# A change to a kernel

A Trainium2 kernel in raw Bass. Each change is traced through the code before it is run; then its result is given, and at the end why.

## The inputs

From the reference program:

~~~python
D_MODEL = 1024
BATCH = 1
SEQ = 512
DEPTH = 2
DEC_BATCH = 8
DEC_SEQ = 1
PAST_LEN = 2048
PAGE_SIZE = 128
N_A_LAYERS = DEPTH // 2
N_B_LAYERS = DEPTH - N_A_LAYERS
GROUP_CH = 16
N_GROUPS = D_MODEL // GROUP_CH
STATE_P = 64
DT_MIN = 0.001
DT_MAX = 0.1
N_HEADS = 16
HEAD_NOPE = 64
HEAD_ROPE = 32
HEAD_V = 64
KV_RANK = 256
Q_RANK = 384
ROPE_BASE = 10000.0
Q_BLOCK = 128
D_FF = 2816
FFN_RES = 0.5
EPS = 1e-6
NEG_BIG = -1e30
kernel_name = "yoco_s5_mla_macaron_step"
~~~

The reference program's inputs, by name, type and shape:

~~~text
x_prompt: float32 [1, 512, 1024]
x_sample: float32 [8, 1, 1024]
state_s5_re: float32 [1, 8, 64, 64]
state_s5_im: float32 [1, 8, 64, 64]
cache_ckv: float32 [160, 128, 256]
cache_kpe: float32 [160, 128, 32]
page_table: int32 [8, 16]
ffn_norm: float32 [2, 2, 1024]
ffn_w_gate: float32 [2, 2, 1024, 2816]
ffn_w_up: float32 [2, 2, 1024, 2816]
ffn_w_down: float32 [2, 2, 2816, 1024]
mix_norm: float32 [2, 1024]
s5_a_re: float32 [1, 64, 64]
s5_a_im: float32 [1, 64, 64]
s5_log_dt: float32 [1, 64]
s5_b_re: float32 [1, 64, 64, 16]
s5_b_im: float32 [1, 64, 64, 16]
s5_c_re: float32 [1, 64, 16, 64]
s5_c_im: float32 [1, 64, 16, 64]
s5_d: float32 [1, 1024]
s5_w_glu_v: float32 [1, 1024, 1024]
s5_w_glu_g: float32 [1, 1024, 1024]
mla_w_dq: float32 [1, 1024, 384]
mla_q_norm: float32 [1, 384]
mla_w_uq: float32 [1, 384, 16, 96]
mla_qn_norm: float32 [1, 64]
mla_qr_norm: float32 [1, 32]
mla_w_o: float32 [1, 1024, 1024]
kv_in_norm: float32 [1024]
kv_w_dkv: float32 [1024, 288]
kv_c_norm: float32 [256]
kv_kpe_norm: float32 [32]
kv_w_uk: float32 [256, 16, 64]
kv_w_uv: float32 [256, 16, 64]
~~~

## The kernel

This version passes the check below. Parts that the changes do not touch are left out, as marked.

~~~python
import math
from contextlib import ExitStack
import numpy as np
import concourse.bass as bass
from concourse import mybir
F32 = mybir.dt.float32
F32R = mybir.dt.float32r
I32 = mybir.dt.int32
BF16 = mybir.dt.bfloat16
ALU = mybir.AluOpType
ACT = mybir.ActivationFunctionType
AX = mybir.AxisListType
P = 128
D = 1024
KD = D // P
# ... lines 16 to 25 left out
GC = 16
NS = 64
L = 8
# ... lines 29 to 36 left out
DQ = DN + DR
# ... lines 38 to 41 left out
QT = QR // P
PAST = 2048
PAGE = 128
NPG = PAST // PAGE
NPOOL = 160
SP_PG = 9
N_SP, N_POOL = 2 * SP_PG - 1, 2 * (NPG - SP_PG) + 1
# ... lines 49 to 85 left out
def constants():
# ... lines 87 to 100 left out
    for h in range(2):
        c[:, C_PAR + h] = (q // GC) % 2 == h
# ... lines 103 to 109 left out
    c[:NG, C_GRP:C_ALL] = np.arange(NG)[:, None] == np.arange(D)[None, :] // GC
# ... lines 111 to 151 left out
class Chain:
    def __init__(self, eng, sem):
        self.eng, self.sem, self.n = eng, sem, 0
    def __call__(self, ins):
        self.n = self.n + 1
        ins.then_inc(self.sem, 1)
        self.eng.wait_ge(self.sem, self.n)
def yoco_step(nc, inp, out):
# ... lines 160 to 163 left out
    with ctx:
        def take(scope, *tensors):
            return [scope.enter_context(nc.sbuf_tensor(*t)) for t in tensors]
        def sem(name):
            return ctx.enter_context(nc.semaphore(name))
        with ExitStack() as end:
            yo, yso = take(end, ("yo", [P, 4, D], F32), ("yso", [NB, D], F32))
        with ExitStack() as s:
            ctc, = take(s, ("ctc", [P, 2, NPAIR, L, GC], F32))
# ... lines 173 to 184 left out
        with ExitStack() as s:
# ... lines 186 to 192 left out
            with ExitStack() as a:
                u, xs, sn, wba = take(
                    a, ("u", [P, KD, TOK], F32), ("xs", [P, 2, NPAIR, NBK, NB8 + 1], F32),
                    ("sn", [P, 2, NPAIR, NB], F32), ("wba", [P, 2, L, P], F32))
        with ExitStack() as s:
            kt, ct, ct0, wb2, stmp, mu = take(
                s, ("kt", [P, 2, L, P], F32), ("ct", [P, 2, L, 2, P], F32), ("ct0", [P, 2, KD, P], F32),
# ... lines 200 to 230 left out
        ps = ctx.enter_context(nc.psum_tensor("ps", [P, 8, 512], F32))
# ... lines 232 to 236 left out
        s0r = sn[:, :, :, :].rearrange("p r n b -> p (r n b)").rearrange("p (j m) -> p j m", j=4)
        c0 = cT[:, :, :].rearrange("p r t -> p (r t)")[:, 0:2 * NPAIR * GC].rearrange("p (r n c) -> p r n c", r=2, n=NPAIR)
        be1 = cst[:, C_COS:C_COS + KD * P].rearrange("p (t m) -> p t m", t=KD)
        be = (be0[:, :, :], be1)
        ktc = sq[:, :, :].rearrange("p a t -> p (a t)")[:, 0:KD * P].rearrange("p (t j c) -> p t j c", t=KD, j=L)
        kfree = kpT[:, 0:512]
        s0 = tb[:, 1, 0:2 * NPAIR * NB].rearrange("p (r n b) -> p r n b", r=2, n=NPAIR)
        mu2 = rstc[:, 0:2 * 4 * NPAIR].rearrange("p (k w n) -> p k w n", k=2, w=4)
        xsf = rbc[0:2 * NPAIR, 0:P]
        ysa, ysb = (rbc[:, P * (1 + i):P * (1 + i) + KD * NB].rearrange("p (t b) -> p t b", t=KD) for i in range(2))
        bnat = tmpc[:, 0].rearrange("p r (n c) -> p r n c", c=GC)
        lam, lam_l, fac = prm(8, 2), prm(2, 2), prm(10, 2)
        lam_r, lam_i, fac_r, fac_i = (prm(8 + i) for i in range(4))
        hfirst = (h0[:, 0:HF, :], h0[:, HF:2 * HF, :])
        def wb(k):
            return wb2[:, :, :] if k % 3 == 2 else wba[:, k % 3]
        def plane(j):
            return bp[:, :, j, :, :].rearrange("p t r s -> p r t s")
        uv = cb[2][:, :, :].rearrange("p g r -> p (g r)")[:, 0:RT * NH * DV].rearrange("p (t m) -> p t m", t=RT)
        pb = ta[:, 0, 0:KB]
        pbT = ta[:, 1, 0:NQ * P].rearrange("p (m q) -> p m q", m=NQ)
        kbT = tb[:, 0, 0:4 * P].rearrange("p (g k) -> p g k", g=4)
        of = sq[:, 0, 0:NH // 2 * NB].rearrange("p (i b) -> p i b", b=NB)
        olat = sq[:, 1, 0:RT * NB * NH].rearrange("p (r b h) -> p r b h", r=RT, b=NB)
        ident = cst[:, C_ID:C_ID + P]
        cosT, sinT = cst[:, C_COS:C_COS + TOK], cst[:, C_SIN:C_SIN + TOK]
        w_in = [sem("w_in0"), sem("w_in1")]
        w_hi, w_lo, w_used = sem("w_hi"), sem("w_lo"), sem("w_used")
        x_in = [sem(f"x_in{j}") for j in range(5)]
        c_in, g_in, p_in, g_zero, filled = sem("c_in"), sem("g_in"), sem("p_in"), sem("g_zero"), sem("filled")
        id_in, gf_in, x_free = sem("ident_in"), sem("ffn_gain_in"), sem("x_free")
        g_tr, g_rdy, x_tr, x_upd, sq_rdy, ss_done = (sem(n) for n in ("g_tr", "g_rdy", "x_tr", "x_upd", "sq_rdy", "ss_done"))
        std_rdy, rstd_rdy, rb_rdy = sem("std_rdy"), sem("rstd_rdy"), sem("rb_rdy")
        xn_rdy, xh_rdy, xl_rdy = sem("xn_rdy"), sem("xh_rdy"), sem("xl_rdy")
        f_sig, f_g, f_u, f_t, f_h, f_hi, f_lo, g_sig = (sem(n) for n in ("f_sig", "f_g", "f_u", "f_t", "f_h", "f_hi", "f_lo", "g_sig"))
        m_zero, d_o2, t_in = sem("mla_zero"), sem("dec_o_head"), sem("trig_in")
        dch, ach, gch = sem("dch"), sem("ach"), sem("gch")
        pa, pd = sem("par_act"), sem("par_dve")
        s_in, s_s0, s_tr, s_u, s_z, s_w, s_e, s_ls, s_bb, s_bp, s_ctc, s_sb = (sem("s5_" + n) for n in (
            "in", "state_in", "tr", "u", "param_sb", "prepared", "param_ps", "lam_cols", "bb", "bp", "c_powers", "copied"))
        s_wb, s_x, s_xe, s_sc, s_sn, s_tp, s_ct, s_yp, s_ysp, s_y1, s_y2 = (sem("s5_" + n) for n in (
            "wb", "x", "x_sb", "scan", "sample", "taps_used", "ct", "y_ps", "ys_ps", "y", "y_sq"))
        s_kd, s_y3, s_y4, s_q5, s_q6, s_q7, s_fp, s_fe, s_fo = (sem("s5_" + n) for n in (
            "taps_d", "y_arg", "y_sig", "ys_out", "ys_hi", "ys_lo", "fin_ps", "fin", "fin_out"))
        k_ev, k_n, k_rot, k_rdy, k_ch, k_cl, k_op, k_oe, k_out = (sem("kv_" + n) for n in (
            "copied", "norm", "rot", "rdy", "hi", "lo", "out_ps", "out_sb", "out"))
        q_c, q_p, q_ev, q_ss, q_sd, q_rs, q_rb, q_ro, q_rot, q_rdy = (sem("q_" + n) for n in (
            "down", "tile", "copied", "ss", "std", "roots", "rb", "roped", "rot", "rdy"))
        l_in, l_tr, l_ev, l_q, l_qe, l_pe, l_s, l_rdy = (sem("lat_" + n) for n in (
            "in", "tr", "ev", "q", "q_sb", "qpe", "snew", "rdy"))
# ... lines 287 to 296 stand in the diff
        SQ = {"load": 0, "ffn00": 8, "glu": 16, "ffn01": 24, "c": 32, "kp": 34, "ffn10": 35, "dq": 43, "wo": 46}
        HID = {"ffn00": 0, "ffn01": NF, "ffn10": 2 * NF, "ffn11": 3 * NF}
        NORM = {"ffn00": 1, "s5": 2, "ffn01": 3, "kv": 4, "ckv": 5, "mla": 6, "ffn11": 7}
        GEN = {"ffn00": 0, "glu": 8, "ffn01": 16, "kv": 24, "ffn10": 32, "mla": 40, "ffn11": XQ + QT}
        GAIN = {"ffn00": G_FFN[0][0], "s5": G_MIX[0], "ffn01": G_FFN[0][1], "kv": G_KV, "ffn10": G_FFN[1][0],
                "mla": G_MIX[1], "ffn11": G_FFN[1][1]}
        NEXT = {"ffn01": "kv", "ffn10": "mla"}
        XN = {"glu": 0}
        XF = {"glu": 0, "kv": KD - 1, "wo": 2 * (KD - 1)}
        LAYER = {"ffn00": (0, 0), "ffn01": (0, 1), "ffn10": (1, 0), "ffn11": (1, 1)}
        KV = at["kv"]
        DQ0, UQ0, PR0, WO0 = at["dq"], at["uq"], at["quad"], at["wo"]
        def halves(ap):
            return ap.rearrange("p (h t) -> p h t", h=2)
        def banks(b, rows=P):
            return ps[0:rows, b:b + 2, 0:HALF]
        def pieces(cuts, size=QTR):
            got = []
            for t in range(-(-TOK // size)):
                a, e = t * size, min(t * size + size, TOK)
                for n, (lo, hi) in enumerate(cuts):
                    if max(a, lo) < min(e, hi):
                        got.append((t, max(a, lo), min(e, hi), n, max(a, lo) - lo))
            return got
        HALVES, SPLIT = pieces([(0, HALF), (HALF, TOK)]), pieces([(0, SEQ), (SEQ, TOK)])
        DEC = slice(HP * (NQ - 1), P)
        ROOT_ROWS, ROOT_COLS, DEC_RB, DEC_Q = 2, NH // 4 + 1, 1, NH // 4 + 1
        root_p, root_m = (sd[:, P * j:P * j + P].rearrange("p (t h) -> p t h", t=NQ) for j in range(2))
        def q_part(i):
            g, m = i // 3, (2, 0, 1)[i % 3]
            return g, m, NH // 2 + g if m == 2 else 2 * g + m
        def query_cols(par):
            def part(first, width, at_):
                def of_(buf, as_read=False):
                    rows = buf[par][:, 0:QT * 4 * DQ].rearrange("p (k m) -> p k m", k=QT)
                    if as_read:
                        return rows.rearrange("p k (h d) -> p k h d", d=DQ)[:, :, :, first:first + width]
                    return rows[:, :, at_:at_ + 4 * width].rearrange("p k (h d) -> p k h d", d=width)
                return of_
            def rotary(b):
                def of_(buf, as_read=False):
                    rows = buf[par][:, 0:QT * 4 * DQ].rearrange("p (k m) -> p k m", k=QT)
                    if as_read:
                        return rows.rearrange("p k (a b d) -> p k a b d", a=2, b=2)[:, :, :, b, DN:DQ]
                    return rows[:, :, 4 * DN + 2 * b * DR:4 * DN + 2 * (b + 1) * DR].rearrange("p k (a d) -> p k a d", a=2)
                return of_
            return part(0, DN, 0), rotary(0), rotary(1)
# ... lines 344 to 421 left out
        def _(sp):
# ... lines 423 to 430 left out
            def ffn(name):
                b, (l, h) = at[name], LAYER[name]
                par = b % 2
                gate = inp["ffn_w_gate"][l, h].rearrange("(k p) f -> p k f", p=P)
                up = inp["ffn_w_up"][l, h].rearrange("(k p) f -> p k f", p=P)
                down = inp["ffn_w_down"][l, h].rearrange("(k p) f -> p k f", p=P)
                def stage1(f, n):
                    load(n, par, gate[:, :, bass.ds(f * P, P)], KD)
                    load(n + 1, 1 - par, up[:, :, bass.ds(f * P, P)], KD)
                if name == "ffn00":
                    load_x(0)
                    load_x(1)
                    load(0, 0, gate[:, :, 0:P], KD)
                    load_x(2)
                    load_x(3)
                    load(1, 1, up[:, :, 0:P], KD)
                    stage1(1, 2)
                    for r, nm_ in enumerate(("re", "im")):
                        sp.dma_start(bnat[:, r], inp[f"s5_b_{nm_}"][0].rearrange("(n h) p c -> (h p) n c", h=2)).then_inc(s_in, 16)
                        sp.dma_start(plane(7)[:, r], inp[f"s5_c_{nm_}"][0].rearrange("(t g) c p -> (g c) t p", g=8)).then_inc(s_in, 16)
                    for half in range(2):
                        with sp.Fori(HF * half + 2 * (half == 0), HF * (half + 1)) as f:
                            stage1(f, f * 2 + half * KD)
                        for d in range(KD):
                            n = 2 * HF * (half + 1) + half * KD + d
                            load(n, n % 2, down[:, half * HF:half * HF + HF, d * P:d * P + P], HF)
                    return
                stage1(0, b)
                with sp.Fori(1, NF) as f:
                    stage1(f, f * 2 + b)
                with sp.Fori(0, KD) as d:
                    for half in range(2):
                        load(d * 2 + (b + 2 * NF + half), (b + half) % 2, down[:, half * HF:half * HF + HF, bass.ds(d * P, P)], HF)
            ffn("ffn00")
            b = at["glu"]
            gv = inp["s5_w_glu_v"][0].rearrange("(k p) f -> p k f", p=P)
            gg = inp["s5_w_glu_g"][0].rearrange("(k p) f -> p k f", p=P)
            load(b, b % 2, gv[:, :, 0:P], KD)
            load(b + 1, (b + 1) % 2, gg[:, :, 0:P], KD)
            sp.wait_ge(w_used, at["glu"])
            for r, nm_ in enumerate(("re", "im")):
                for j in range(2):
                    sp.dma_start(s0r[:, 2 * r + j, :], inp[f"state_s5_{nm_}"][0, 4 * j:4 * j + 4].rearrange(
                        "b (n h) p -> (b n) (h p)", h=2)).then_inc(s_s0, 16)
            sp.wait_ge(s_ct, 1)
            sp.wait_ge(s_kd, 1)
# ... lines 477 to 483 stand in the diff
                load(d * 2 + b, b % 2, gv[:, :, bass.ds(d * P, P)], KD)
                load(d * 2 + (b + 1), (b + 1) % 2, gg[:, :, bass.ds(d * P, P)], KD)
            ffn("ffn01")
            dkv = inp["kv_w_dkv"].rearrange("(k p) f -> p k f", p=P)
            for j in range(RT):
                load(KV + j, (KV + j) % 2, dkv[:, :, j * P:j * P + P], KD)
            sp.wait_ge(w_lo, KV + 1)
            for j in range(4):
                sp.dma_start(raw[(KV + 2) % 2][:, 0:KD * P].rearrange("p (k r m) -> p k r m", k=KD, r=4)[:, :, j, :],
                             dkv[:, :, R:R + DR]).then_inc(w_in[(KV + 2) % 2], 16)
            ffn("ffn10")
            dq = inp["mla_w_dq"][0].rearrange("(k p) f -> p k f", p=P)
            for j in range(QT):
                load(DQ0 + j, (DQ0 + j) % 2, dq[:, :, j * P:j * P + P], KD)
            uq = inp["mla_w_uq"][0].rearrange("(k p) h d -> p k (h d)", p=P)
            for j in range(2):
                load(UQ0 + j, (UQ0 + j) % 2, uq[:, :, j * 4 * DQ:(j + 1) * 4 * DQ], QT, 4 * DQ)
            sp.wait_ge(w_used, DQ0)
            sp.dma_start(uk[:, :, :], inp["kv_w_uk"].rearrange("(t p) h d -> p t (h d)", p=P)).then_inc(l_in, 16)
            for j in range(2, NH // 4):
                load(UQ0 + j, (UQ0 + j) % 2, uq[:, :, j * 4 * DQ:(j + 1) * 4 * DQ], QT, 4 * DQ)
            ukd = inp["kv_w_uk"].rearrange("(t p) h d -> p t (h d)", p=P)
            uvd = inp["kv_w_uv"].rearrange("(t p) h d -> p t (h d)", p=P)
            def load_quad(q):
                n, par = PR0 + q, (PR0 + q) % 2
                sp.wait_ge(w_lo, n - 1)
                for o, src in ((0, ukd), (2 * RT, uvd)):
                    sp.dma_start(raw[par][:, o * P:(o + 2 * RT) * P].rearrange("p (t m) -> p t m", t=RT),
                                 src[:, :, 2 * q * P:2 * (q + 1) * P]).then_inc(w_in[par], 16)
            wo = inp["mla_w_o"][0].rearrange("(k p) f -> p k f", p=P)
            load_quad(0)
            load_quad(1)
            def nope_rows(i):
                for h in range(2):
                    sp.dma_start(qs[0:DN, 2 * (i % 2) + h, :], qq[DN * h:DN * h + DN, i, 0:SEQ]).then_inc(a_qs[i % 2], 16)
            def rope_rows(i):
                sp.wait_ge(q_rdy, i // 2 + 1)
                for h in range(2):
                    r0 = DN * h + DR * (i % 2)
                    sp.dma_start(qs[DN:DQ, 2 * (i % 2) + h, :], qq[r0:r0 + DR, NH // 2 + i // 2, 0:SEQ]).then_inc(a_qs[i % 2], 16)
            number, pages = page_loader(sp, d_in, range(SP_PG), range(SP_PG - 1))
            sp.wait_ge(q_ev, NQT)
            nope_rows(0)
            sp.wait_ge(q_ss, NQT)
            for j in range(4):
                sp.dma_start(kk[DN:DQ, j, :], kpT[DN:DQ, 0:SEQ]).then_inc(a_kp, 16)
# ... lines 530 to 561 left out
        def _(act):
# ... lines 563 to 717 left out
            def c_columns():
                act.wait_ge(s_e, 3)
                act.wait_ge(s_w, W_LAM)
                for h in range(2):
                    for r in range(2):
                        src = ps[0:NS, 4 + 2 * r:6 + 2 * r, :].rearrange("p b (n h c) -> p (b n) h c", h=2, c=GC)
# ... lines 724 to 736 left out
                for h in range(2):
                    last = run(wb(k)[:, :, h * NS:h * NS + NS], bp[:, t, :, r, :], ACT.Copy, scale=cst[:, C_PAR + h:C_PAR + h + 1])
                last.then_inc(s_wb, 1)
            def chunk_inputs(t):
                act.wait_ge(s_x, 2 * t + 2)
                x_ps = ps[:, QP * (t % 2):QP * (t % 2) + QP, 0:2 * XW].rearrange("p q (r w) -> p r q w", r=2)
                for r in range(2):
                    x_b = x_ps[:, r, :, 0:NCH].rearrange("p q (b m) -> p q m b", m=NBK)
                    run(xs[:, r, QP * t:QP * t + QP, 1:NBK, 0:NB8], x_b[:, :, 0:NBK - 1, :], ACT.Copy)
                    run(xs[:, r, QP * t:QP * t + QP, 0, 1:NB8 + 1], x_b[:, :, NBK - 1, :], ACT.Copy)
                run(xsm[:, :, QP * t:QP * t + QP, :], x_ps[:, :, :, NCH:XW], ACT.Copy).then_inc(s_xe, 1)
            weights(0, 0)
            act.wait_ge(rb_rdy, NORM["s5"])
            run(rbc[:, 0:SEQ], ps[:, 6, :], ACT.Copy)
            run(rbc[:, SEQ:TOK], ps[:, 7, 0:NB], ACT.Copy).then_inc(s_sb, 1)
            act.wait_ge(s_e, 3 + KD)
            run(ktc.rearrange("p t j c -> p (t j c)").rearrange("p (b m) -> p b m", b=2), ps[:, 0:2, :], ACT.Copy).then_inc(s_sb, 1)
            weights(0, 1)
            act.wait_ge(s_tr, 1)
            run(s0[:, :, :, :], ps[:, 5, :].rearrange("p (r b n) -> p r n b", r=2, b=NB), ACT.Copy).then_inc(s_sb, 1)
            weights(1, 0)
            for t in range(KD):
                if t + 1 < KD:
                    weights(t + 1, 1)
                if t + 2 < KD:
                    weights(t + 2, 0)
                chunk_inputs(t)
            def out_matrices(t):
                act.wait_ge(s_ct, CT_0 if t == 2 else CT[t - 1])
                act.wait_ge(s_yp, t - 1)
                for h in range(2):
                    rows = slice(NS * h, NS * h + NS)
                    for r in range(2):
                        last = run(ct[rows, t % 2, :, r, :].rearrange("p j (q h c) -> p j q h c", q=QP, h=2)[:, :, :, h, :],
                                   ctc[rows, r, QP * t:QP * t + QP, :, :].rearrange("p q j c -> p j q c"), ACT.Copy)
                last.then_inc(s_ct, 1)
            def squared(t):
                act.wait_ge(s_yp, t + 1)
                if t == 0:
                    act.wait_ge(s_sn, 1)
                if t >= 2:
                    act.wait_ge(xl_rdy, GEN["glu"] + t - 1)
                run(tb[:, t % 2, 0:SEQ], ps[:, Y_BANK[t], :], ACT.Square, scale=math.sqrt(0.044715)).then_inc(s_y2, 1)
            def sigmoid(t):
                act.wait_ge(s_y3, t + 2)
                run(tb[:, t % 2, 0:SEQ], tb[:, t % 2, 0:SEQ], ACT.Sigmoid, scale=2.0 * math.sqrt(2.0 / math.pi)).then_inc(s_y4, 1)
            def hi_out(t):
# ... lines 784 to 807 stand in the diff
            out_matrices(5)
            act.wait_ge(s_fe, 1)
            for r in range(2):
                for j in range(2):
                    act.dma_start(out[4 + r][0].rearrange("b (n h) p -> n b (h p)", h=2)[16 * j:16 * j + 16],
                                  sn[:, :, :, :].rearrange("p r n b -> p (r n b)")[:, (2 * r + j) * P:(2 * r + j + 1) * P]).then_inc(s_fo, 16)
            squared(4)
            for t in range(5, KD):
                if t == KD - 1:
                    act.wait_ge(s_q5, 1)
                    act.wait_ge(s_ct, CT[KD - 1])
                    run(xh[:, :, SEQ:TOK], ysb, ACT.Copy).then_inc(s_q6, 1)
                squared(t)
                sigmoid(t - 1)
                hi_out(t - 1)
            sigmoid(KD - 1)
            hi_out(KD - 1)
            act.wait_ge(s_fp, 2)
            run(xsf, ps[0:2 * NPAIR, 7, P:2 * P], ACT.Copy).then_inc(s_fe, 1)
            act.wait_ge(s_fe, 2)
            for r in range(2):
                act.dma_start(out[2 + r][0, 0].rearrange("(n h) p -> n (h p)", h=2), xsf[NPAIR * r:NPAIR * r + NPAIR, :]).then_inc(s_fo, 16)
            act.dma_start(cst[:, C_COS:C_ST], inp["consts"][:, C_COS:C_ST]).then_inc(t_in, 16)
            his(g0 + 1)
            his(g0 + 2)
            for d in range(KD):
                if d < KD - 1:
                    his(g0 + 2 * d + 3)
                else:
                    high_freed("ffn01", "glu")
                act.wait_ge(w_used, g0 + 2 * d + 2)
                run(halves(tb[:, d % 2, :]), banks(5), ACT.Sigmoid).then_inc(g_sig, 1)
                if d == KD - 1:
                    act.wait_ge(x_upd, UPD["glu"] + KD)
                    high("ffn01", d)
                square(SQ["glu"] + d, d % 2, x[:, d, :], (x_upd, UPD["glu"] + d + 1))
                if d < KD - 1:
                    his(g0 + 2 * d + 4)
            ffn("ffn01")
            his(KV + 1)
            std(SQ["ffn01"] + KD, D, 5)
            his(KV + 2)
            his(KV + 3)
            high_freed("ffn10", "kv")
            act.wait_ge(w_used, KV + 3)
            high("ffn10", KD - 1)
            for k in range(RT + 1):
# ... lines 855 to 1009 left out
        def _(dve):
# ... lines 1011 to 1240 left out
            def output_power(j, ta_, tb_):
# ... lines 1242 to 1245 left out
                t0, t1 = (a.rearrange("p r (n c) -> p r n c", c=GC) for a in (ta_, tb_))
                src, dst = c0 if j == 1 else ctc[:, :, :, j - 2, :], ctc[:, :, :, j - 1, :]
                re, im = (lst[:, 0, i, :].unsqueeze(2).to_broadcast([P, NPAIR, GC]) for i in range(2))
# ... lines 1249 to 1263 left out
            same = stmp[:, 0, 0:GC]
            own(V.tensor_reduce(same, cst[:, C_ST:C_ST + NS].rearrange("p (k c) -> p c k", c=GC), AX.X, ALU.add))
            dd = stmp[:, 1, 0:KD * GC].rearrange("p (t c) -> p t c", c=GC)
            own(tt(dd, same.unsqueeze(1).to_broadcast([P, KD, GC]), gain[:, G_D:G_D + KD].unsqueeze(2).to_broadcast([P, KD, GC]), ALU.mult))
            dve.wait_ge(s_sb, SB_TAPS)
            tt(ktc[:, :, 0, :], ktc[:, :, 0, :], dd, ALU.add).then_inc(s_kd, 1)
            dve.wait_ge(s_kd, 1)
# ... lines 1271 to 1570 left out
        def _(pe):
# ... lines 1572 to 1590 left out
            def turn(dst, src, rows=P):
                return nc.tensor.transpose(dst, src, ident[0:rows, 0:rows])
            def sums(tick, par_, first, bank=4, rows=P, src=sq):
                pe.wait_ge(sq_rdy, tick + 1)
                for j in range(NQ):
                    got = mm(ps[HP * j:HP * j + HP, bank, 0:QTR], ones[0:rows, 0:HP], src[0:rows, par_, j * QTR:j * QTR + QTR],
# ... lines 1597 to 1813 left out
                got.then_inc(s_e, 1)
            def keep_busy():
                mm(ps[:, 3, :], ident, x[:, 0, 0:SEQ], start=True, stop=True, skip_group_check=True)
            def tap_products(t):
                if t == 0:
                    pe.wait_ge(s_w, W_BT)
                    pe.wait_ge(s_ctc, L - 1)
                    pe.wait_ge(x_upd, UPD["ffn00"] + KD - 1)
                c = t % 4 * P
                for r in range(2):
                    for q in range(QP):
                        cols, n = slice(32 * q, 32 * q + 32), QP * t + q
                        mm(ps[cols, t // 4, c:c + GC], be[r][:, t, cols], c0[:, r, n, :],
                           start=r == 0, stop=r == 1, skip_group_check=True)
                for r in range(2):
                    for q in range(QP):
                        cols, n = slice(32 * q, 32 * q + 32), QP * t + q
                        got = mm(ps[cols, t // 4, c + GC:c + L * GC], be[r][:, t, cols],
                                 ctc[:, r, n, 0:L - 1, :].rearrange("p j c -> p (j c)"),
                                 start=r == 0, stop=r == 1, skip_group_check=True)
                got.then_inc(s_e, 1)
            ffn_first()
            pe.wait_ge(s_s0, 64)
            for j in range(4):
                got = turn(ps[:, 5, j * P:j * P + P], s0r[:, j, :])
            got.then_inc(s_tr, 1)
            keep_busy()
            for t in range(KD):
                pe.wait_ge(s_u, t + 1)
                if t == 0:
                    pe.wait_ge(s_sb, SB_TAPS)
                    pe.wait_ge(x_upd, UPD["ffn00"] + KD)
                elif t == 1:
                    pe.wait_ge(s_sb, SB_STATE)
                else:
                    pe.wait_ge(s_xe, t - 1)
                for r in range(2):
                    k = 2 * t + r
                    pe.wait_ge(s_wb, k + 1)
                    for i in range(L):
                        for q in range(QP):
                            rows = slice(32 * q, 32 * q + 32)
                            mm(ps[:, QP * (t % 2) + q, r * XW:r * XW + NCH], wb(k)[rows, L - 1 - i, :], u[rows, t, i * NCH:(i + 1) * NCH],
                               start=i == 0, stop=i == L - 1, skip_group_check=True)
                    for q in range(QP):
                        rows = slice(32 * q, 32 * q + 32)
                        got = mm(ps[:, QP * (t % 2) + q, r * XW + NCH:(r + 1) * XW], wb(k)[rows, 0, :], u[rows, t, SEQ:TOK],
# ... lines 1861 to 1867 stand in the diff
                if t == 7:
                    pe.wait_ge(xn_rdy, XN["glu"] + 4)
                for j in range(L):
                    got = mm(ps[:, Y_BANK[t], j * NCH:SEQ], kt[:, t % 2, j, :], u[:, t, 0:(L - j) * NCH], start=j == 0, stop=False, skip_group_check=True)
                got.then_inc(s_tp, 1)
            def from_states(t):
                pe.wait_ge(s_ct, CT[t])
                pe.wait_ge(s_sc, t + 1)
                for i in range(L):
                    for r in range(2):
                        for q in range(QP):
                            cols = slice(32 * q, 32 * q + 32)
                            got = mm(ps[cols, Y_BANK[t], i * NCH:i * NCH + NCH].rearrange("p (b m) -> p b m", m=NBK), ct[:, t % 2, i, r, cols],
                                     xs[:, r, QP * t + q, :, 0:NB8].rearrange("p m b -> p b m"), start=False, stop=i == L - 1 and r == 1, skip_group_check=True)
                got.then_inc(s_yp, 1)
            def sample():
                pe.wait_ge(s_xe, KD)
                pe.wait_ge(s_ct, CT_0)
                pe.wait_ge(s_sn, 1)
                for t in range(KD):
                    for r in range(2):
                        for q in range(QP):
                            cols = slice(32 * q, 32 * q + 32)
                            got = mm(ps[cols, 7, NB * t:NB * t + NB], ct0[:, r, t, cols], sn[:, r, QP * t + q, :],
                                     start=r == 0, stop=r == 1, skip_group_check=True)
                got.then_inc(s_ysp, 1)
                for r in range(2):
                    for j in range(2):
                        got = turn(ps[:, 6, (2 * r + j) * P:(2 * r + j) * P + P], sn[:, r, 16 * j:16 * j + 16, :].rearrange("p n b -> p (n b)"))
                got.then_inc(s_fp, 1)
            taps(0)
            taps(1)
            sample()
            from_states(0)
            from_states(1)
            taps(2)
            from_states(2)
            taps(3)
            from_states(3)
            for t in range(4, KD):
                taps(t)
            for t in range(4, KD):
                from_states(t)
            pe.wait_ge(s_y1, 1)
            turn(ps[0:2 * NPAIR, 7, P:2 * P], xs[:, :, :, 0, NB8].rearrange("p r n -> p (r n)")).then_inc(s_fp, 1)
            g0, U, S = at["glu"], UPD["glu"], SQ["glu"]
            for d in range(KD):
# ... lines 1915 to 2019 left out
            def values(q, part):
# ... lines 2021 to 2023 left out
                for t in range(2):
                    rows = slice((2 * part + t) * P, (2 * part + t + 1) * P)
                    for r in range(RT):
                        for m, (w, c) in enumerate(terms):
                            at_ = (RT + r) * 2 * P
                            got = mm(ps[:, bank, t * 2 * P:(t + 1) * 2 * P], c[:, r, rows], w[par_][:, at_:at_ + 2 * P],
# ... lines 2030 to 2085 left out
                        got = mm(ps[DR * h:DR * h + DR, 2 + n, t * P:t * P + P], ident[:, row:row + 1].to_broadcast([P, DR]),
                                 rstc[:, P:2 * P], start=True, stop=True, skip_group_check=True)
                got.then_inc(q_rb, 1)
            def decode_roots():
                pe.wait_ge(q_rs, 1)
                pe.wait_ge(l_ev, NH // 2)
                pe.wait_ge(q_ro, NH // 4)
                for i in range(NQT):
                    w, r0, at_ = (DN, 2 * i, 2 * NB) if i < NH // 2 else (DR, 4 * (i - NH // 2), 3 * NB)
                    for h in range(P // w):
                        row = HP * (NQ - 1) + r0 + (h if w == DN else Q_POS[h])
                        got = mm(ps[w * h:w * h + w, 6, i * NB:i * NB + NB], ident[DEC, row:row + 1].to_broadcast([HP, w]),
                                 rstd[DEC, at_:at_ + NB], start=True, stop=True, skip_group_check=True)
                got.then_inc(q_rb, 1)
            def latent_queries():
                pe.wait_ge(q_ro, DEC_Q)
                for r in range(RT):
                    for i in range(NH // 2):
                        c = (r * (NH // 2) + i) * NB
                        for h in range(2):
                            got = mm(ps[:, 6 + h, c:c + NB], ukT[DN * h:DN * h + DN, i, r, :], qq[DN * h:DN * h + DN, i, SEQ:TOK],
                                     start=True, stop=True, skip_group_check=True)
                got.then_inc(l_q, 1)
            def new_scores():
                pe.wait_ge(l_qe, 1)
                pe.wait_ge(l_pe, 1)
                for r in range(RT):
                    mm(ps[0:NB, 6, 0:NB * HP], cT[:, r, SEQ:TOK], qlat[:, r, :, :].rearrange("p b h -> p (b h)"), start=r == 0, stop=False)
                got = mm(ps[0:NB, 6, 0:NB * HP], kpT[0:DR, SEQ:TOK], qpe[0:DR, :, 0, :], start=False, stop=True)
                got.then_inc(l_s, 1)
            keys(0)
            keys(1)
            decode_roots()
            spread_roots(0)
            pe.wait_ge(q_rs, ROOT_ROWS)
            turn(ps[:, 7, 0:P], rstc[:, 0:P]).then_inc(q_rot, 1)
            spread_roots(1)
            values(0, 0)
            spread_roots(2)
            spread_roots(3)
            pe.wait_ge(q_rdy, 2)
            latent_queries()
            values(0, 1)
            new_scores()
            for n in range(NSS):
                scores(0, n)
            def turned(b, q):
# ... lines 2133 to 2139 stand in the diff
                for s in range(4):
                    if q < 8:
                        src = cb[j][:, 4 * (q % 4) + s, (q // 4) * P:(q // 4) * P + P]
                    else:
                        src = kb[j][:, 4 * s:4 * s + 4, :].rearrange("p g e -> p (g e)")
                    got = turn(ps[:, (0, 1, 7)[n % 3], s * P:s * P + P], src)
                got.then_inc(d_t, 1)
            for i in range(NH // 2):
                more = i + 1 < NH // 2
                if more:
                    scores(i + 1, 0)
                if i >= 1:
                    weighted(i - 1)
                turned_probs(i, 0)
                if more:
                    scores(i + 1, 1)
                turned_probs(i, 1)
                if i + 2 < NH // 2:
                    keys(i + 2)
                if more:
                    scores(i + 1, 2)
                turned_probs(i, 2)
                if more:
                    scores(i + 1, 3)
                turned_probs(i, 3)
                if not more:
                    turned(0, 0)
                turned_probs(i, 4)
                if not more:
                    turned(0, 1)
                turned_probs(i, 5)
                if i + 2 < NH // 2:
                    values(i // 2 + 1, i % 2)
            for q in range(2, 6):
                turned(0, q)
            weighted(NH // 2 - 1)
            for q in range(6, 9):
                turned(0, q)
            def wo_half(d, half, k0, k1):
                pe.wait_ge(w_lo, WO0 + d + 1)
                hi_, lo_ = (wh[(WO0 + d) % 2], wl[(WO0 + d) % 2]) if d < 2 else (w4h[:, d - 2], w4l[:, d - 2])
                for k in range(k0, k1):
                    for m, (w, srcs_) in enumerate(((hi_, (xh, xl)), (lo_, (xh,)))):
                        for s, src in enumerate(srcs_):
                            got = mm(ps[:, d + 4 * half, 0:HALF], w[:, k * P:k * P + P], src[:, k, half * HALF:half * HALF + HALF],
                                     start=k == 0 and m == 0 and s == 0, stop=k == KD - 1 and m == 1)
# ... lines 2186 to 2264 left out
        def _(pool):
# ... lines 2266 to 2271 left out
            rows = [(0, 32, inp["ffn_norm"].rearrange("l s (k p) -> (l s k) p", p=P)),
# ... lines 2273 to 2277 left out
            for r0, n, src in rows:
# ... lines 2279 to 2319 left out
            for r in range(2):
                for h in range(2):
                    rows = slice(NS * h, NS * h + NS)
                    last = G.tensor_copy(be[r][rows].rearrange("p t (q h c) -> p t q h c", q=QP, h=2)[:, :, :, h, :],
                                         bnat[rows, r].rearrange("p (t q) c -> p t q c", q=QP))
# ... lines 2325 to 2347 left out
                m = 2 * m
                own(last)
            for k in range(2):
                src = mu2[:, 0] if k else mu[:, NBK - 1]
                t0, t1 = (kfree[:, 256 * i:256 * i + 2 * NPAIR].rearrange("p (r n) -> p r n", r=2) for i in range(2))
                T(t0, src[:, 0:1, :].to_broadcast([P, 2, NPAIR]), src[:, 0:2, :], ALU.mult)
                own(T(t1, src[:, 1:2, :].to_broadcast([P, 2, NPAIR]), src[:, 2:4, :], ALU.mult))
                own(T(mu2[:, k, 0:2, :], t0, t1, ALU.add))
                G.tensor_scalar(mu2[:, k, 2, :], mu2[:, k, 1, :], -1.0, None, ALU.mult)
                last = G.tensor_copy(mu2[:, k, 3, :], mu2[:, k, 0, :])
                if k == 0:
                    own(last)
            last.then_inc(s_w, 1)
            pool.wait_ge(w_used, at["glu"])
            G.memset(xs[:, :, :, 0, 0:1], 0.0)
            def out_matrices(t):
                if t >= 2:
                    pool.wait_ge(s_yp, t - 1)
                for h in range(2):
                    rows = slice(NS * h, NS * h + NS)
                    for r in range(2):
                        last = G.tensor_copy(ct[rows, t % 2, :, r, :].rearrange("p j (q h c) -> p j q h c", q=QP, h=2)[:, :, :, h, :],
                                             ctc[rows, r, QP * t:QP * t + QP, :, :].rearrange("p q j c -> p j q c"))
                last.then_inc(s_ct, 1)
                pool.wait_ge(s_ct, CT[t])
            pool.wait_ge(s_wb, 4)
            G.memset(kt[:, :, :, :], 0.0).then_inc(s_ct, 1)
            pool.wait_ge(s_ctc, L)
            for t in range(2):
                pool.wait_ge(s_wb, 4 * t + 8)
                own(G.memset(ct[:, t], 0.0))
                out_matrices(t)
            pool.wait_ge(s_wb, 2 * KD)
            own(G.memset(ct0[:, :, :, :], 0.0))
            for h in range(2):
                rows = slice(NS * h, NS * h + NS)
                for r in range(2):
                    last = G.tensor_copy(ct0[rows, r, :, :].rearrange("p t (q h c) -> p (t q) h c", q=QP, h=2)[:, :, h, :], c0[rows, r, :, :])
            last.then_inc(s_ct, 1)
            pool.wait_ge(s_ct, CT_0)
            pool.wait_ge(s_xe, KD)
            pool.wait_ge(s_sb, SB_STATE)
            half = kfree[:, 0:512].rearrange("p (r n b) -> p r n b", r=2, n=NPAIR)
            for i, dst in enumerate((sn[:, :, :, :], half)):
                for r in range(2):
                    last = T(dst[:, r], lst[:, 0, 2 * i + r, :].unsqueeze(2).to_broadcast([P, NPAIR, NB]), s0[:, i, :, :], ALU.mult)
# ... lines 2394 to 2402 stand in the diff
            pool.dma_start(out[8][:, 0, :], cks[:, 0:R]).then_inc(k_out, 16)
            pool.dma_start(out[9][:, 0, :], cks[:, R:R + DR]).then_inc(k_out, 16)
            pool.wait_ge(x_upd, UPD["ffn10"] + KD)
            G.memset(qlat[:, :, :, :], 0.0)
            G.memset(qpe[:, :, :, :], 0.0).then_inc(m_zero, 1)
            number, pages = page_loader(pool, d_kin, range(SP_PG, NPG), range(SP_PG - 1, NPG))
            for b in range(AHEAD):
                number(b)
            for b in range(NB):
                pages(b)
INS = ["x_prompt", "x_sample", "state_s5_re", "state_s5_im", "cache_ckv", "cache_kpe", "page_table",
       "ffn_norm", "ffn_w_gate", "ffn_w_up", "ffn_w_down", "mix_norm",
       "s5_a_re", "s5_a_im", "s5_log_dt", "s5_b_re", "s5_b_im", "s5_c_re", "s5_c_im", "s5_d", "s5_w_glu_v", "s5_w_glu_g",
       "mla_w_dq", "mla_q_norm", "mla_w_uq", "mla_qn_norm", "mla_qr_norm", "mla_w_o",
       "kv_in_norm", "kv_w_dkv", "kv_c_norm", "kv_kpe_norm", "kv_w_uk", "kv_w_uv"]
OUTS = [(1, SEQ, D), (NB, 1, D), (1, 1, NG, NS), (1, 1, NG, NS), (1, NB, NG, NS), (1, NB, NG, NS),
        (1, SEQ, R), (1, SEQ, DR), (NB, 1, R), (NB, 1, DR)]
def kernel(**inputs):
    import concourse.bacc as bacc
    from concourse.bass_utils import run_bass_kernel_spmd
    nc = bacc.Bacc("TRN2", target_bir_lowering=False, num_devices=1)
    arrays = {name: np.ascontiguousarray(inputs[name]) for name in INS}
    arrays["consts"] = constants()
    inp = {name: nc.dram_tensor(name, a.shape, mybir.dt.from_np(a.dtype), kind="ExternalInput").ap()
           for name, a in arrays.items()}
    out = [nc.dram_tensor(f"out_{i}", shape, F32, kind="ExternalOutput").ap() for i, shape in enumerate(OUTS)]
    yoco_step(nc, inp, out)
    r = run_bass_kernel_spmd(nc, [arrays], core_ids=[0])
    return tuple(r.results[0][f"out_{i}"] for i in range(len(OUTS)))
~~~

## The check

Each version is built for the chip and then run in the instruction-level simulator with its race detector on. The run must end, and the outputs must be finite and agree with the reference within bounds. A version can fail by a data race, a semaphore race, a deadlock, NaN or inf, wrong values, a read of memory that it has not written, or a refusal by the build. The simulator fills memory that was never written with NaN and refuses most reads of bytes that still belong to an earlier tile.

## Change 1, to the kernel above

~~~diff
--- before.py
+++ after.py
@@ -287,10 +287,11 @@
         a_k, a_ke, a_v, a_ve, a_mk, a_s, a_m, a_e, a_p, a_t, a_te, a_to, a_o, a_oh, a_ol, a_kp = (sem("att_" + n) for n in (
             "k", "k_sb", "v", "v_sb", "mask", "s", "max", "exp", "p", "tr", "tr_a", "tr_d", "o", "oh", "ol", "kpe"))
         a_qs = [sem("att_qs0"), sem("att_qs1")]
-        d_in, d_kin = [sem(f"dec_in{j}") for j in range(3)], [sem(f"dec_kin{j}") for j in range(3)]
+        d_in, d_kin = [sem(f"dec_in{j}") for j in range(3)], [sem(f"pool_in{j}") for j in range(3)]
         d_uv, d_pt, d_t, d_ta, d_td, d_s, d_m, d_e, d_pt2, d_pe, d_o, d_oe, d_rt, d_w, d_we, d_ws, d_wp, d_l, d_fin, d_of, d_oh, d_ol = (
             sem("dec_" + n) for n in ("uv", "pt", "tr", "tr_a", "tr_d", "s", "max", "exp", "p_tr", "p_sb", "o", "o_sb", "rows",
                                       "logw", "w", "w_norm", "w_ps", "lat_ps", "fin", "of", "oh", "ol"))
+        s_kp, KP_ALL = d_kin[0:2], 3 * 16 * (P // GC // 2)
         s_kb = [sem("s5_taps_blocks0"), sem("s5_taps_blocks1")]
         y_tr, y_sb, y_out = sem("y_tr"), sem("y_sb"), sem("y_out")
         UPD = {"load": 0, "half": 8, "ffn00": 16, "glu": 24, "ffn01": 32, "ffn10": 40, "wo": 48, "ffn11": 56}
@@ -477,7 +478,7 @@
             for t in range(KD):
                 if t >= 2:
                     sp.wait_ge(s_tp, t - 1)
-                for g in range(P // GC):
+                for g in range(P // GC if t < 2 else P // GC // 2):
                     rows = slice(GC * g, GC * g + GC)
                     sp.dma_start(kt[rows, t % 2, :, rows], ktc[rows, t, :, :]).then_inc(s_kb[t % 2], 16)
             with sp.Fori(1, KD) as d:
@@ -784,24 +785,24 @@
                 act.wait_ge(xn_rdy, XN["glu"] + t + 1)
                 act.wait_ge(s_ct, CT[min(t + 1, KD - 1)])
                 run(xh[:, t, 0:SEQ], tb[:, t % 2, 0:SEQ], ACT.Copy).then_inc(xh_rdy, 1)
+            act.wait_ge(s_fp, 1)
+            run(sn[:, :, :, :].rearrange("p r n b -> p (r n b)"), ps[:, 6, :], ACT.Copy).then_inc(s_fe, 1)
+            out_matrices(2)
             act.wait_ge(s_y1, 1)
             run(ysb, ysa, ACT.Square, scale=math.sqrt(0.044715)).then_inc(s_y2, 1)
             act.wait_ge(s_y3, 1)
             run(ysb, ysb, ACT.Sigmoid, scale=2.0 * math.sqrt(2.0 / math.pi)).then_inc(s_y4, 1)
-            act.wait_ge(s_fp, 1)
-            run(sn[:, :, :, :].rearrange("p r n b -> p (r n b)"), ps[:, 6, :], ACT.Copy).then_inc(s_fe, 1)
-            out_matrices(2)
             squared(0)
+            out_matrices(3)
             sigmoid(0)
             hi_out(0)
-            out_matrices(3)
             squared(1)
             sigmoid(1)
             hi_out(1)
+            out_matrices(4)
             squared(2)
             sigmoid(2)
             hi_out(2)
-            out_matrices(4)
             squared(3)
             sigmoid(3)
             hi_out(3)
@@ -1861,7 +1862,9 @@
                                  start=True, stop=True, skip_group_check=True)
                     got.then_inc(s_x, 1)
             def taps(t):
-                pe.wait_ge(s_kb[t % 2], (t // 2 + 1) * 16 * (P // GC))
+                pe.wait_ge(s_kb[t % 2], 16 * (P // GC) + (t // 2) * 16 * (P // GC // 2))
+                if t >= 2:
+                    pe.wait_ge(s_kp[t % 2], (t // 2) * 16 * (P // GC // 2))
                 pe.wait_ge(s_xe, KD if t >= 4 else KD - 1)
                 if t == 6:
                     pe.wait_ge(s_fe, 1)
@@ -2133,7 +2136,7 @@
                 j, n = b % 3, b * 9 + q
                 if q == 0:
                     pe.wait_ge(d_in[j], (b // 3 + 1) * 16 * N_SP)
-                    pe.wait_ge(d_kin[j], (b // 3 + 1) * 16 * N_POOL)
+                    pe.wait_ge(d_kin[j], (b // 3 + 1) * 16 * N_POOL + (KP_ALL if j < 2 else 0))
                 if n >= 3:
                     b0, q0 = divmod(n - 3, 9)
                     pe.wait_ge(d_td if q0 % 2 else d_ta, (4 if q0 % 2 else 5) * b0 + q0 // 2 + 1)
@@ -2394,9 +2397,19 @@
             own(last)
             own(T(sn[:, :, :, :], sn[:, :, :, :], half, ALU.add))
             T(sn[:, :, :, :], sn[:, :, :, :], xsm[:, :, :, :], ALU.add).then_inc(s_sn, 1)
+            pool.wait_ge(s_kd, 1)
+            def tap_blocks(t):
+                pool.wait_ge(s_tp, t - 1)
+                for g in range(P // GC // 2, P // GC):
+                    rows = slice(GC * g, GC * g + GC)
+                    pool.dma_start(kt[rows, t % 2, :, rows], ktc[rows, t, :, :]).then_inc(s_kp[t % 2], 16)
+            for t in range(2, 6):
+                tap_blocks(t)
             pool.wait_ge(s_ct, CT[5])
-            for t in range(6, KD):
-                out_matrices(t)
+            out_matrices(6)
+            tap_blocks(6)
+            out_matrices(7)
+            tap_blocks(7)
             pool.wait_ge(k_oe, 1)
             pool.dma_start(out[6][0].rearrange("(t p) r -> p t r", p=P), cko[:, :, 0:R]).then_inc(k_out, 16)
             pool.dma_start(out[7][0].rearrange("(t p) r -> p t r", p=P), cko[:, :, R:R + DR]).then_inc(k_out, 16)
~~~

### Trace

1. The hunks, in order.
- H1: the `d_kin` semaphores are renamed `pool_in{j}`. New: `s_kp = d_kin[0:2]` and `KP_ALL = 3*16*4 = 192`.
- H2 (SP): for t ≥ 2 only blocks g = 0..3 of `kt` are loaded, on `s_kb[t % 2]`.
- H3 (ACT): the `ps[:, 6]`→`sn` copy and `out_matrices(2)` move before the `ysb` Square and Sigmoid. `out_matrices(3)` moves before `sigmoid(0)`, and `out_matrices(4)` before `squared(2)`. Touches `sn`, `ct`, bank 6, `s_ct`, `s_yp`, `s_fe`, `s_y1`..`s_y4`.
- H4 (PE `taps`): new `s_kb` target, new wait on `s_kp` for t ≥ 2.
- H5 (PE `turned`): the `d_kin[j]` target gains `KP_ALL` for j < 2.
- H6 (Pool): waits `s_kd`, then DMAs blocks g = 4..7 of `kt` for t = 2..7 on `s_kp[t % 2]`, the last two interleaved with `out_matrices(6)` and `(7)`.

2. Do the `s_kb` counts meet the new targets? With P // GC = 8, SP adds 128 at t = 0 and t = 1, then 64 per t. `s_kb[0]` runs 128, 192, 256, 320 for t = 0, 2, 4, 6. The wait `128 + (t//2)*64` gives the same four numbers, and likewise for odd t. Could loads for t+2 fill the count for t? SP issues them after `wait_ge(s_tp, t + 1)`, which needs `taps(t)` finished, so one batch at a time is in flight per semaphore.

3. Do the `s_kp` counts agree? Each `tap_blocks` adds 4×16 = 64. `s_kp[0]` reaches 64, 128, 192 at t = 2, 4, 6, and `s_kp[1]` the same at t = 3, 5, 7. PE waits `(t//2)*64` = 64, 128, 192. The total per semaphore is 192 = `KP_ALL`. The `pool.wait_ge(s_tp, t - 1)` separates batches as in step 2.

4. Can the shared `d_kin` mix tap and page increments? Pool issues `pages(b)` after `pool.wait_ge(k_oe, 1)` and `wait_ge(x_upd, UPD["ffn10"] + KD)`. These depend on PE work far after `taps(7)`, which waited for 192 on `s_kp[1]`, and `taps(6)`, which did so on `s_kp[0]`. All tap increments have therefore landed before any page DMA starts. In `turned`, b = 0 needs 16×15 + 192 = 432, b = 2 needs 240, and b = 7 (j = 1) needs 720 + 192 = 912. The tap DMAs come from the same GpSimd queue as the pages. The body of `page_loader` is left out, so any wait of its own on `d_kin` is not visible.

5. `kt` hazards. Pool writes slot t%2, last read by `taps(t-2)`, whose final matmul raises `s_tp` to t−1. The Trainium skill, "TensorE: Matmul & The Clock Gate", states that matmuls complete in program order, so that increment covers all eight reads. SP writes rows 0..63 and Pool rows 64..127, which are disjoint. The zero fill `G.memset(kt...)` raises `s_ct` to 1, and Pool has since passed `wait_ge(s_ct, CT_0)`. SBUF to SBUF in fp32 with the partition on dim 0 is a plain DMA, legal from GpSimd.

6. `ktc` reads by Pool. DVE's add raises `s_kd` after it waited `s_sb ≥ SB_TAPS` for ACT's copy, and `pool.wait_ge(s_kd, 1)` precedes the first DMA. `ktc` aliases `sq`. The next printed writer is `square(SQ["glu"] + d, ...)`, gated on `x_upd`, which follows the GLU matmuls issued after `taps(7)` waited for every block.

7. Does Pool's new blocking close a cycle? The PE order is taps 0, 1, sample, fs0, fs1, taps 2, fs2, taps 3, fs3, taps 4..7, fs4..7. `s_sn` is raised before the first `tap_blocks`, so `sample` proceeds.
- tb(2) needs `s_tp` 1 and tb(3) needs 2, both met early.
- tb(4) needs `taps(2)`, and tb(5) needs `taps(3)`, which follows fs2 and so needs ACT's `out_matrices(2)`, not Pool.
- Pool then waits CT[5]. ACT's `out_matrices(5)` needs `s_yp` 4 (fs3).
- Pool's `out_matrices(6)` waits `s_yp ≥ 5`. By `got.then_inc(s_yp, 1)`, fs0..fs3 give 4, and fs4 gives 5.

8. Following that last point: fs4 stands in `for t in range(4, KD): from_states(t)`, after `for t in range(4, KD): taps(t)`. So PE must pass `taps(6)` and `taps(7)` before it issues fs4. `taps(6)` begins with `pe.wait_ge(s_kp[0], 192)`. At that point `s_kp[0]` is 128 from tb(2) and tb(4). The last 64 come only from `tap_blocks(6)`, which Pool issues after `out_matrices(6)`, whose first line for t ≥ 2 is `pool.wait_ge(s_yp, t - 1)` = 5. PE waits on Pool and Pool waits on PE. Only `from_states` increments `s_yp` in the printed code, so it stays at 4. The page increments on `d_kin[0]` lie later still in Pool's own stream. The cycle holds on every schedule. Before the change SP alone fed `taps(6)`, gated on `s_tp ≥ 5` only, so no such cycle existed.

9. Is anything met earlier, in the ACT reorder? The `sn` overwrite waits `s_fp ≥ 1`, raised by the transposes after the sample matmuls, so PE's reads of `sn` are done. Was there a DVE reader of `sn`, or of bank 6, that the dropped `s_y1`/`s_y3` waits covered? The DVE lines around `s_y1` are left out. The printed path has `ysa` coming from bank 7, a different bank, and `sn` being read by PE only. The waits on `s_y1` and `s_y3` remain, only later.

10. `out_matrices(2)` waits CT_0 and `s_yp ≥ 1`, so fs0 has finished reading `ct` slot 0. fs0 needs `s_sc` and CT[0], not ACT's `ysb` work. If DVE's scan is ordered before its `s_y3` step, this holds no cycle, but that order is left out. `out_matrices(3)` waits CT[2] and `s_yp ≥ 2`, and `out_matrices(4)` waits CT[3] and `s_yp ≥ 3`. The fs1 and fs2 these need depend on CT[1] and CT[2], already raised. The order of `s_y2` increments (ysb, squared 0, 1, ...) and of `s_y4` is unchanged. The `s_ct` increments stay serialised by the CT[t−1] waits. `taps(2)` has no printed wait on `sigmoid(0)`.

11. Weighing. The counts in steps 2 to 4 agree, and the new `kt` and `ktc` accesses are ordered. The ACT reorder shows no fault in the printed lines, though the DVE side is unseen. The cycle of step 8 is certain: PE stops at `taps(6)` with `s_kp[0]` = 128 < 192, while Pool stops in `out_matrices(6)` with `s_yp` = 4 < 5. The run should end in a deadlock.

Verdict before the run: it deadlocks (chance of passing: 2 in 100).

### Result

The version deadlocked.

~~~text
DeadlockException: Deadlock detected!
simulate(): machine quiescent with 21 timeline(s) still parked — deadlock:
  core 0 I-17457: parked on SemWait { wait: SyncWait { sync_type: semaphore, id: 165, ant_name: Some("s5_y_ps"), wait_mode: sem_ge_imm, wait_value: Some(5), wait_reg: None }, receive_overhead_ns: 35 }
  core 0 I-214: parked on SemWait { wait: SyncWait { sync_type: semaphore, id: 103, ant_name: Some("w_lo"), wait_mode: sem_ge_reg, wait_value: None, wait_reg: Some("SP_tmp_211") }, receive_overhead_ns: 0 }
  core 0 I-2383: parked on SemWait { wait: SyncWait { sync_type: semaphore, id: 165, ant_name: Some("s5_y_ps"), wait_mode: sem_ge_imm, wait_value: Some(5), wait_reg: None }, receive_overhead_ns: 4 }
  core 0 I-4564: parked on SemWait { wait: SyncWait { sync_type: semaphore, id: 168, ant_name: Some("s5_y_sq"), wait_mode: sem_ge_imm, wait_value: Some(6), wait_reg: None }, receive_overhead_ns: 7 }
[cut]
~~~

## Trying a fix

Step 8 found it. Two printed waits on `s5_y_ps` ≥ 5 match Pool's `out_matrices(6)` and ACT's `squared(4)`; the message is cut before any PE wait on `pool_in0`. The repair must feed `taps(6)` and `taps(7)` before Pool needs fs4, so both tap batches move ahead of `out_matrices(6)`.

~~~diff
--- before.py
+++ after.py
@@ -2404,11 +2404,9 @@
                     rows = slice(GC * g, GC * g + GC)
                     pool.dma_start(kt[rows, t % 2, :, rows], ktc[rows, t, :, :]).then_inc(s_kp[t % 2], 16)
-            for t in range(2, 6):
+            for t in range(2, KD):
                 tap_blocks(t)
             pool.wait_ge(s_ct, CT[5])
-            out_matrices(6)
-            tap_blocks(6)
-            out_matrices(7)
-            tap_blocks(7)
+            for t in range(6, KD):
+                out_matrices(t)
             pool.wait_ge(k_oe, 1)
             pool.dma_start(out[6][0].rearrange("(t p) r -> p t r", p=P), cko[:, :, 0:R]).then_inc(k_out, 16)
~~~

`tap_blocks(6)` and `tap_blocks(7)` now need only `s_tp` 5 and 6, raised by `taps(4)` and `taps(5)` without fs4. PE can then pass both taps and issue fs4, which frees Pool's `out_matrices(6)`. The totals stay 192 per semaphore. What remains at risk is the unseen body of `page_loader`, which may wait on the shared `d_kin`, and any left-out user that the ACT reorder exposes later. Chance of passing: 82 in 100.

The patched version passed the check.

The run confirms that the cycle is gone and that no other fault stopped the check; the patched version was not run on a chip. The patch cures the fault. It gives up the interleaving of the last two tap batches with `out_matrices(6)` and `out_matrices(7)`, but fs4, which `out_matrices(6)` needs, already follows `taps(7)`. The ACT reorder and the shared `d_kin` passed with the rest, but no run tested them alone.

## Why change 1 failed

The deciding rule comes from the code: an engine stopped in `wait_ge` issues nothing behind it, so a load that PE needs before fs4 cannot stand behind Pool's wait for fs4. The earlier kernel had the same `s_yp` wait on Pool, but SP loaded all eight blocks. A chip would hang too (not run): the Trainium skill, "Debugging Trainium Hangs", names unsatisfiable semaphore waits as a cause of hangs.

The trace in hindsight. Step 8 decided it, and its counts hold. Its "`taps(6)` begins with" is inexact: the wait for `s_kb[0]` ≥ 320 stands first, SP meets it once `s_tp` reaches 5, and the `s_kp[0]` wait comes second.

Step 9 is false in "`sn` being read by PE only": Pool reads it in `T(sn..., sn..., xsm, ALU.add)` before raising `s_sn`, and ACT's `dma_start(out[4 + r]...)` reads it after `s_fe` ≥ 1. Both reads are ordered, so the verdict stands.

Step 9's "`ysa` coming from bank 7" is a guess; its writer is left out. Steps 4 (`page_loader`), 6 (the body of `square`) and 10 (DVE order) also rested on left-out lines. The patched version keeps the ACT reorder and the shared `d_kin`, and the simulator found no fault there.

To carry over. When a load that one engine waits for moves onto another engine's stream, list every wait standing before it in that stream. Check that none of them depends, directly or through other engines, on an instruction that the waiting engine issues only after its wait for the load.
